# A change to a kernel

A Trainium2 kernel in raw Bass. Each change is traced through the code before it is run; then its result is given, and at the end why.

## The inputs

From the reference program:

~~~python
D_MODEL = 1024
BATCH = 1
SEQ = 256
DEPTH = 2
POOL_GROUPS = 4
POOL_GROUP_DIM = 64
POOL_WINDOWS = (2, 4, 8, 16)
D_POOL = POOL_GROUPS * POOL_GROUP_DIM
D_CONV = 256
CONV_WIDTH = 31
N_HEADS = 8
N_KV_HEADS = 2
HEAD_DIM = 64
D_ATTN = N_HEADS * HEAD_DIM
D_KV = N_KV_HEADS * HEAD_DIM
IDX_HEADS = 8
IDX_DIM = 64
TOPK_MAX = 256
Q_BLOCK = 128
ROPE_THETA = 10000.0
N_BRANCH = 3
IN_SIZES = (D_POOL, 2 * D_CONV, D_ATTN, D_KV, D_KV, IDX_HEADS * IDX_DIM, IDX_DIM, IDX_HEADS, N_BRANCH * D_MODEL)
D_IN = sum(IN_SIZES)
D_FF = 2816
FFN_CONV_WIDTH = 3
LN_EPS = 1e-5
DEEPNORM_ALPHA = (2 * DEPTH) ** 0.25
DEEPNORM_BETA = (8 * DEPTH) ** -0.25
DEPTH_2 = 4
GRID_W = 64
CTX_LEN = 256
N_MIXERS = 3
MIX_WIDTH = D_MODEL
A_HEADS = 16
A_KV_HEADS = 4
A_GROUP = A_HEADS // A_KV_HEADS
A_IN = A_HEADS * HEAD_DIM + 2 * A_KV_HEADS * HEAD_DIM + MIX_WIDTH
B_HEADS = MIX_WIDTH // HEAD_DIM
WIN_H = 8
WIN_W = 16
B_IN = 3 * B_HEADS * HEAD_DIM + MIX_WIDTH
C_V_DIM = 2 * HEAD_DIM
def setup_inputs(seed=0):
    out = dict(first_inputs(seed))
    for name, value in second_inputs(seed + 1).items():
        if name != "x":
            out[name + "_2"] = value
    return out
def setup_inputs(seed=0):
    import zlib
    import numpy as np
    out = dict(_drawn_inputs(seed))
    spreads = {}
    factors = {'b_in': 5.788,
     'conv_dw_b': 7.286,
     'conv_ln_g': 8.0,
     'conv_ln_b': 8.0,
     'ffn_dw_b': 6.487,
     'norm_g_2': 8.0,
     'ada_b_2': 7.906,
     'a_q_g_2': 8.0,
     'a_k_g_2': 8.0,
     'b_q_g_2': 8.0,
     'b_k_g_2': 8.0,
     'b_rpb_2': 8.0,
     'c_q_g_2': 8.0,
     'c_k_g_2': 8.0,
     'c_lam_q1_2': 64.0,
     'c_lam_k1_2': 64.0,
     'c_lam_q2_2': 7.067,
     'c_lam_k2_2': 8.0,
     'c_subln_g_2': 8.0}
    for name, (base, spread) in spreads.items():
        noise = np.random.default_rng([zlib.crc32(name.encode()), seed]).standard_normal(out[name].shape)
        drawn = base * np.exp(spread * noise) if base else spread * noise
        out[name] = __import__('jax').numpy.asarray(drawn.astype(out[name].dtype))
    for name, factor in factors.items():
        out[name] = (out[name] * factor).astype(out[name].dtype)
    return out
~~~

## The kernel

This version passes the check below. Parts that the changes do not touch are left out, as marked.

~~~python
from contextlib import ExitStack
import math
import concourse.bass as bass
import numpy as np
from concourse import mybir
P = 128
D = 1024
KC = D // P
T = 256
C = 256
N2 = T + C
DEPTH = 2
DEPTH2 = 4
HD = 64
# ... lines 15 to 17 left out
D_FF = 2816
FC = D_FF // P
NG = 3 * KC
TOPK = 64
ALPHA = (2 * DEPTH) ** 0.25
LN_EPS = 1e-5
# ... lines 24 to 27 left out
GRID_W = 64
# ... lines 29 to 32 left out
FILL = [2, 2, 2, 2, 2]
# ... lines 34 to 48 left out
def const_layout():
    at, out = 0, {}
    def put(name, w):
        nonlocal at
        out[name] = (at, w)
        at += w
# ... lines 55 to 71 left out
CL, NC_COLS = const_layout()
N_TILES = DEPTH * (5 + 1 + 4 + 2 + 5 + NG + KC + KC + 2 * FC + FC) + DEPTH2 * 24 + sum(
    2 * n_kv_chunks(k) + 3 * KC for k in KINDS)
def tile_plan():
    plan, at = "", {}
    def put(name, l, kinds):
# ... lines 78 to 93 stand in the diff
        put("v", L, "R" * nk)
        put("k", L, "P" * nk)
        put("qz", L, "PP" * KC)
        put("last", L, "RRRR" * FILL_SLOT[L])
        put("w_out", L, "P" * KC)
    assert len(plan) == N_TILES
    return plan, at
PLAN, AT = tile_plan()
SPLIT_NO = np.cumsum([k != "R" for k in PLAN]) - 1
def build_program(nc, wall, consts, pos, x_in, ctx_in, nbias, y_out):
    F = mybir.dt.float32
# ... lines 105 to 109 left out
    with ExitStack() as stack:
# ... lines 111 to 125 left out
        x2 = sb("x2", [P, KC, N2])
# ... lines 127 to 131 left out
        g_hi = split_buffer("g_hi", [KC, T], 0)
        g_lo = split_buffer("g_lo", [KC, T], 2048)
# ... lines 134 to 147 left out
        d1 = sb("d1", [P, KC, T])
        sq = sb("sq", [P, 4, N2])
        sq8 = sq[:, :, :].rearrange("p a (b t) -> p (a b) t", b=2)
        rstd = sb("rstd", [P, N2])
        sc_c = sb("sc_c", [P, 2 * KC])
        th_c = sb("th_c", [P, 2 * KC])
        ada = sb("ada", [P, DEPTH2, 24, 2])
        mod = sb("mod", [P, KC, 2])
        raw = sb("raw", [P, 2, N2])
        shf = sb("shf", [P, 2, N2])
        rot = sb("rot", [P, 2, N2])
        pt = sb("pt", [P, 2, N2])
        pr = sb("pr", [P, 3, N2])
# ... lines 161 to 169 left out
        qT = d1[:, 4:8, :].rearrange("p (s a) t -> p s (a t)", s=2)
        W1 = TAPS - 1 + T
        cpad = r1f[:, 0:2 * W1].rearrange("p (j t) -> p j t", j=2)
# ... lines 173 to 179 stand in the diff
        relu = raw[:, :, 0:384]
        e1 = shf[:, :, 0:384]
        yev = pt
        mev = rot
        fst = d1[:, 0:6, :]
        posi, ki32 = d1[:, 5, :].bitcast(I32), d1[:, 6, :].bitcast(I32)
# ... lines 186 to 200 left out
        sbk = [psum(f"score{i}") for i in range(2)]
        tb = psum("tbank")
        ob = psum("obank")
        st = psum("stat")
        def cc(name, i=0, n=1):
            o, _ = CL[name]
            return cst[:, o + i:o + i + n]
        def cw(name):
            o, w = CL[name]
            return cst[:, o:o + w]
# ... lines 211 to 217 stand in the diff
            s_ready s_relu relu_used score_ready s_max exp_done t_ready t_read o_ready o_read oT_ready
            y_evac y_gated merged_ready mix_evac mix_used ff_evac ff_conv ff_tanh ff_ready
            k_sq ss_ready rk_ready q_sq qss_ready qss_read rq_ready z_evac zs_ready gated_ready comb_ready
            oss_ready ors_ready osb_ready nb_used v_ready k_used lam_sum lam_exp gs_ready yo_evac yo_used st_read""".split()
        S = {n: sem(n) for n in names}
# ... lines 223 to 234 left out
        def units(kind, need_ctx):
            tiles = (0, 1, 2) if need_ctx else (0, 1)
# ... lines 237 to 249 left out
        def rbase(L):
            return 10 * DEPTH + kbase(L) + KC * L
# ... lines 252 to 254 left out
            return KC * len(units(KINDS[L], L < DEPTH2 - 1))
        def ebase(L):
# ... lines 257 to 263 stand in the diff
            if s < 16 * DEPTH:
                l, i = s // 16, s % 16
# ... lines 266 to 269 left out
            else:
                eng.wait_ge(S["exp_done"], s - 16 * DEPTH + 8 * DEPTH + 1)
        @block.sync
        def _(sp):
# ... lines 274 to 278 left out
            sp.dma_start(x2[:, :, T:N2], ctx_in).then_inc(S["ctx_in"], 16)
# ... lines 280 to 287 left out
            for m in range(0, KC, 2):
                sp.wait_ge(S["x2_ready"], (DEPTH2 - 1) * KC + m + 2)
                sp.dma_start(y_out[:, m:m + 2, :], x2[:, m:m + 2, 0:T]).then_inc(S["out_done"], 16)
            sp.wait_ge(S["out_done"], 16 * KC // 2)
        @block.tensor
        def _(pe):
            n = dict(tile=0, g=0, s=0, t=0, o=0, h=0, ada=0)
            c_vec = sc_c[:, :].rearrange("p (k v) -> p k v", v=2)
            def tile(after=0):
                t = n["tile"] + after
# ... lines 298 to 303 stand in the diff
            def tile_done(ins):
                t = n["tile"]
                ins.then_inc(slot_used[t % RING] if PLAN[t] == "R" else S["split_done"], 1)
                n["tile"] += 1
# ... lines 308 to 311 left out
            def bank():
                g = n["g"]
                if g >= 3:
# ... lines 315 to 329 stand in the diff
                    pass
            def h_wait(k):
                pe.wait_ge(S["h_ready"], (n["h"] - 1) * KC + k + 1)
            def ada_row():
                out = bank()
                for j in range(4):
                    w = tile()
                    for k in range(KC):
                        ins = pe.matmul(out[0:2, j * P:(j + 1) * P], c_vec[:, k, :], w[:, k, :],
                                        start=(k == 0), stop=(k == KC - 1))
                        if k < KC - 1:
                            yield
                    tile_done(ins)
                    yield
            def ada_columns():
                r = n["ada"]
                n["ada"] += 1
# ... lines 347 to 362 stand in the diff
                        pe.wait_ge(S["consts_in"], 16)
                    if i:
                        pe.wait_ge(S["r_ready"], (i - 1) * KC + m + 1)
                    ins = pe.matmul(st[:, 0:T], cw("ones_d"), r1[:, m, :], start=(m == 0), stop=(m == KC - 1))
# ... lines 367 to 384 stand in the diff
                for t in range(2):
                    for k in range(KC):
                        ins = pe.matmul(out[:, t * P:(t + 1) * P], x2[:, k, t * P:(t + 1) * P], w[:, k, :],
# ... lines 388 to 464 left out
                for m in range(KC):
# ... lines 466 to 474 left out
                    out = bank()
# ... lines 476 to 479 left out
                    tile_done(ins)
# ... lines 481 to 490 stand in the diff
                        slot = m * FC + k
                        if m == 0:
                            pe.wait_ge(S["ff_ready"], l * FC + k + 1)
                        if slot % KC == 0:
                            w = tile()
# ... lines 496 to 502 stand in the diff
            def transpose_bank(src, blocks):
                if n["t"]:
                    pe.wait_ge(S["t_read"], n["t"])
                for j in range(blocks):
                    ins = pe.transpose(tb[:, j * P:(j + 1) * P], src(j), ident)
                ins.then_inc(S["t_ready"], 1)
                n["t"] += 1
            def block2(L):
# ... lines 511 to 513 left out
                for m in range(KC):
                    pe.wait_ge(S["x2_sq"], L * KC + m + 1)
                    ins = pe.matmul(st[:, :], cw("ones_d"), sq[:, m % 4, :], start=(m == 0), stop=(m == KC - 1))
                    ins.then_inc(S["sq_summed"], 1)
# ... lines 518 to 521 left out
                def ones_head(j):
# ... lines 523 to 525 left out
                    pe.matmul(st[:, :], cw("ones_head"), sq[:, j % 2, :], start=True, stop=True).then_inc(S["ss_ready"], 1)
                pe.wait_ge(S["h_full"], (6 + L) * KC)
# ... lines 528 to 538 left out
                for j in range(nk):
                    run(chunk(h(N2), N2, h_wait if j == 0 else None))
# ... lines 541 to 654 left out
                for m in range(2):
                    if m == 0:
                        pe.wait_ge(S["gated_split"], (L + 1) * KC)
# ... lines 658 to 666 stand in the diff
        @block.scalar
        def _(act):
            n = dict(tile=0, g=0, step=0, ada=0, row=0, hi=0)
            def seq(ins):
# ... lines 671 to 679 stand in the diff
                        act.wait_ge(slot_used[t % RING], t // RING + 1)
                    else:
                        act.wait_ge(S["split_done"], int(SPLIT_NO[t]) + 1)
                n["g"] += 1
                return gb[(n["g"] - 1) % 3]
            def hi_parts(last):
                while n["hi"] <= min(last, N_TILES - 1):
                    t = n["hi"]
                    n["hi"] += 1
                    if PLAN[t] != "R":
                        q = int(SPLIT_NO[t])
                        act.wait_ge(wslot[t % RING], 16 * (t // RING + 1))
                        if q >= SPLITS:
                            act.wait_ge(S["split_done"], q - SPLITS + 1)
# ... lines 694 to 700 stand in the diff
            def ada_columns_out():
                r = n["ada"]
                n["ada"] += 1
                act.wait_ge(S["ada_col"], r + 1)
                b = op(0)
# ... lines 706 to 737 stand in the diff
                    act.activation(raw[:, R % 2, 0:T], b[:, 0:T], ACT.Identity, bias=cc(name, j)).then_inc(S["raw_ready"], 1)
                    act.wait_ge(S["raw_ready"], R + 1)
                    act.sem_inc(S["bank_read"], 1)
# ... lines 741 to 746 stand in the diff
                act.sem_inc(S["vw_evac"], 1)
                for j in range(2):
                    b = op()
                    seq(act.activation(zt[:, j, 0:T], b[:, 0:T], ACT.Identity, bias=half[:, l, 2 * j:2 * j + 1], scale=0.5))
                    act.sem_inc(S["bank_read"], 1)
                    b = op()
                    seq(act.activation(zt[:, j, T:2 * T], b[:, 0:T], ACT.Tanh, bias=half[:, l, 2 * j + 1:2 * j + 2], scale=0.5))
                    act.sem_inc(S["bank_read"], 1)
                    act.sem_inc(S["conv_ab"], 1)
                for j in range(2):
                    b = op()
                    seq(act.activation(upool[:, j, 16:16 + T], b[:, 0:T], ACT.Identity, bias=cc(f"b_pool{l}", j)))
                    act.sem_inc(S["bank_read"], 1)
                act.sem_inc(S["pool_in"], 1)
# ... lines 761 to 763 left out
                for i in range(NG):
                    if i < 8:
# ... lines 766 to 770 left out
                        act.activation(relu[:, i % 2, :], sbk[i % 2][:, 0:384], ACT.Relu).then_inc(S["s_relu"], 1)
# ... lines 772 to 780 left out
                    act.activation(gates[:, i, :], b[:, 0:T], ACT.Tanh, bias=half[:, l, 4 + i:5 + i], scale=0.5)\
                        .then_inc(S["bank_read"], 1)
# ... lines 783 to 792 left out
                    if i == 10:
# ... lines 794 to 796 left out
                        act.activation(zh[:, 0, 0:T], rstd[:, 0:T], ACT.Square).then_inc(S["crstd"], 1)
# ... lines 798 to 803 left out
                for m in range(KC):
# ... lines 805 to 808 left out
                    act.activation(yev[:, m % 2, :], b[:, :], ACT.Copy, scale=0.5).then_inc(S["bank_read"], 1)
                    n["g"] += 1
                    b = gb[(n["g"] - 1) % 3]
                    seq(act.activation(mev[:, m % 2, 0:T], b[:, 0:T], ACT.Copy, scale=0.5))
                    act.sem_inc(S["bank_read"], 1)
                    act.sem_inc(S["y_evac"], 1)
                for m in range(KC):
# ... lines 816 to 837 stand in the diff
                    act.wait_ge(S["ff_ready"], J - 1)
                act.activation(sbk[J % 2][:, 0:T], fst[:, 2 * (J % 3), :], ACT.Tanh, scale=0.5).then_inc(S["ff_tanh"], 1)
            def residual_chunk(l, which, m, tiles):
                M = (2 * l + which) * KC + m
                b = op(tiles)
                if M >= 2:
                    act.wait_ge(S["r_ready"], M - 1)
                seq(act.activation(pt[:, m % 2, 0:T], b[:, 0:T], ACT.Copy))
                act.sem_inc(S["bank_read"], 1)
                act.sem_inc(S["mix_evac"], 1)
            def block2(L):
# ... lines 849 to 854 left out
                for m in range(KC):
                    if L == 0:
                        act.wait_ge(S["h_full"], 4 * KC + m + 1)
                        act.wait_ge(S["ctx_in"], 16)
                    else:
                        act.wait_ge(S["x2_ready"], (L - 1) * KC + m + 1)
                    if m >= 4:
                        act.wait_ge(S["sq_summed"], L * KC + m - 3)
                    act.activation(sq[:, m % 4, :], x2[:, m, :], ACT.Square).then_inc(S["x2_sq"], 1)
                act.wait_ge(S["sq_summed"], (L + 1) * KC)
                seq(act.activation(lnv, st[:, :], ACT.Ln, bias=EPC[:, 1:2]))
                seq(act.activation(rstd[:, :], lnv, ACT.Exp, scale=-0.5))
                act.activation(zh[:, 0, :], rstd[:, :], ACT.Square).then_inc(S["rstd_ready"], 1)
                for m in range(KC):
                    act.wait_ge(S["normed"], (5 + L) * KC + m + 1)
                    act.activation(h2[:, m, 0:T], h2[:, m, 0:T], ACT.Identity, bias=ada[:, L, m, 0:1], scale=mod[:, m, 0:1])\
                        .then_inc(S["h_full"], 1)
                for _ in range(FILL_RMS[L]):
                    ada_row_out()
                act.wait_ge(S["h_full"], (6 + L) * KC)
                for m in range(KC):
                    act.wait_ge(S["h_ctx"], L * KC + m + 1)
                    act.activation(h_hi[:, m, :], h2[:, m, :], ACT.Copy).then_inc(S["h_hi_ready"], 1)
                def evac_qk(R, dst_sq, gain, signal, N):
# ... lines 879 to 882 left out
                    act.activation(raw[:, R % 2, 0:N], b[:, 0:N], ACT.Identity, scale=gain).then_inc(S["raw_ready"], 1)
                    act.wait_ge(S["raw_ready"], R + 1)
                    act.sem_inc(S["bank_read"], 1)
                    act.sem_inc(signal, 1)
                def rk(j):
# ... lines 888 to 893 left out
                    act.activation(zh[:, j % 2, :], zt[:, j % 2, :], ACT.Square).then_inc(S["rk_ready"], 1)
                for j in range(nk):
                    b = op()
                    seq(act.activation(vv[:, :, j * P:(j + 1) * P], b[:, :].rearrange("p (t n) -> p t n", t=4), ACT.Copy))
                    act.sem_inc(S["bank_read"], 1)
                    act.sem_inc(S["v_ready"], 1)
# ... lines 900 to 908 left out
                def evac_z(c):
# ... lines 910 to 915 left out
                    act.sem_inc(S["bank_read"], 1)
                    act.sem_inc(S["z_evac"], 1)
# ... lines 918 to 950 left out
                for m in range(KC):
                    b = op()
                    M = L * KC + m
                    if M >= 2:
                        act.wait_ge(S["x2_ready"], M - 1)
                    if need_ctx:
                        act.activation(rot[:, m % 2, T:N2], b[:, T:N2], ACT.Copy, scale=ada[:, L, 16 + m, 1:2])
                    seq(act.activation(rot[:, m % 2, 0:T], b[:, 0:T], ACT.Copy, scale=ada[:, L, 16 + m, 0:1]))
                    act.sem_inc(S["bank_read"], 1)
                    act.sem_inc(S["yo_evac"], 1)
            act.wait_ge(S["rope_args"], 1)
            act.activation(cos1, d1[:, 0, :], ACT.Sin)
            act.activation(sin1, d1[:, 1, :], ACT.Sin).then_inc(S["rope_tab"], 1)
# ... lines 964 to 972 stand in the diff
        def _(dve):
            n = dict(step=0, t=0, o=0, h=0, lo=0)
            def split_to(last):
                lo_parts(dve, "D", last, n)
            def seq(ins):
                n["step"] += 1
                ins.then_inc(S["dve_step"], 1)
                dve.wait_ge(S["dve_step"], n["step"])
            def refine(y, y2, mean_sq, scale, eps, read=None):
                x = zs[:, 0, 0:y.shape[1]]
                ins = dve.tensor_scalar(x, mean_sq, scale, eps, ALU.mult, ALU.add)
                seq(ins)
                if read:
                    dve.sem_inc(S[read], 1)
                seq(dve.scalar_tensor_tensor(y2, y2, -0.5, x, ALU.mult, ALU.mult))
                seq(dve.scalar_tensor_tensor(y, y2, 1.5, y, ALU.add, ALU.mult))
            def layer_norm(i, g_name, b_name=None):
                dve.wait_ge(S["mean_ready"], i + 1)
# ... lines 991 to 1010 stand in the diff
                    dve.wait_ge(S["sin_mul"], turned(R) - 1)
                dve.stream_shuffle(shf[:, R % 2, 0:N], raw[:, R % 2, 0:N], [(i + 16) % 32 for i in range(32)]).then_inc(S["shuffled"], 1)
                seq(dve.tensor_tensor(dst, raw[:, R % 2, 0:N], cos, ALU.mult))
                dve.sem_inc(S["raw_used"], 1)
            def rope_end(R, N, dst, scale=None):
# ... lines 1016 to 1024 left out
            def block1(l):
                seq(dve.memset(cpad[:, :, 0:TAPS - 1], 0.0))
                dve.memset(upool[:, :, 0:16], 0.0).then_inc(S["pads"], 1)
                first = AT["heads", l]
# ... lines 1029 to 1044 left out
                for i in range(NG):
# ... lines 1046 to 1073 left out
                    if i == 9:
# ... lines 1075 to 1077 left out
                        dve.tensor_tensor(cacc[:, 1, :], cacc[:, 1, :], st[:, 0:T], ALU.subtract).then_inc(S["conv_centred"], 1)
# ... lines 1079 to 1097 left out
                    if 0 <= u - 1 < 8:
# ... lines 1099 to 1103 left out
                        dve.tensor_copy(pt[:, v % 2, 0:384], tb[:, 0:384]).then_inc(S["t_read"], 1)
# ... lines 1105 to 1124 left out
                for half_ in range(2):
                    dve.wait_ge(S["t_ready"], n["t"] + 1)
                    seq(dve.tensor_copy(oT1[:, 2 * half_:2 * half_ + 2, :], tb[:, :].rearrange("p (c t) -> p c t", c=2)))
                    dve.sem_inc(S["t_read"], 1)
                    n["t"] += 1
                dve.sem_inc(S["oT_ready"], 1)
# ... lines 1131 to 1144 left out
                for j in range(FC):
                    J = l * FC + j
                    for v in range(2):
# ... lines 1148 to 1154 left out
                        dve.sem_inc(S["bank_read"], 1)
                        if v == 0:
                            dve.sem_inc(S["ff_conv"], 1)
# ... lines 1158 to 1163 left out
            def ff_gate(l, J, j):
# ... lines 1165 to 1171 left out
                dve.tensor_tensor(ff_lo[:, j, :], ff, ff_hi[:, j, :].bitcast(F), ALU.subtract).then_inc(S["ff_ready"], 1)
            def residual(l, which, m):
                M = (2 * l + which) * KC + m
                split_to((AT["down", l] + (m * FC + FC - 1) // KC if which else AT["w_o", l] + m) + AHEAD)
                dve.wait_ge(S["h_full"], (2 * l + which + 1) * KC)
                dve.wait_ge(S["mix_evac"], M + 1)
                dve.scalar_tensor_tensor(r1[:, m, :], x2[:, m, 0:T], ALPHA, pt[:, m % 2, 0:T], ALU.mult, ALU.add).then_inc(S["r_ready"], 1)
            def block2(L):
# ... lines 1180 to 1184 left out
                bias = cst[:, CL["ada_b"][0] + 24 * L:CL["ada_b"][0] + 24 * L + 24]
                dve.wait_ge(S["ada_evac"], 6 * L + 4)
# ... lines 1187 to 1191 left out
                dve.wait_ge(S["rstd_ready"], 5 + L + 1)
                refine(rstd[:, :], zh[:, 0, :], st[:, :], 1.0, EPS)
                for m in range(KC):
                    dve.tensor_tensor(h2[:, m, :], x2[:, m, :], rstd[:, :], ALU.mult).then_inc(S["normed"], 1)
                for m in range(KC):
                    dve.wait_ge(S["h_hi_ready"], n["h"] * KC + m + 1)
                    dve.tensor_tensor(h_lo[:, m, :], h2[:, m, :], h_hi[:, m, :].bitcast(F), ALU.subtract).then_inc(S["h_ready"], 1)
# ... lines 1199 to 1212 left out
                for j in range(nk):
                    R = rbase(L) + j
# ... lines 1215 to 1235 left out
                def biggest(c, u):
# ... lines 1237 to 1245 left out
                    if kind == "B" and t < 2:
# ... lines 1247 to 1252 left out
                        if t == 1:
                            dve.sem_inc(S["nb_used"], 1)
# ... lines 1255 to 1280 left out
                def group(c, u):
# ... lines 1282 to 1291 left out
                    dve.tensor_copy(pt[:, g % 2, :], tb[:, :]).then_inc(S["t_read"], 1)
                    n["t"] += 1
                def output(c, u):
# ... lines 1295 to 1313 left out
                    if u == NU - 1:
                        if kind == "C":
                            output_squares(c)
                        else:
                            dve.sem_inc(S["osb_ready"], 1)
# ... lines 1319 to 1336 left out
                def gate_out(c):
# ... lines 1338 to 1341 left out
                    dve.sem_inc(S["t_read"], 1)
                    dve.sem_inc(S["gated_ready"], 1)
                def place(c):
                    return (c + nk) % KC
                def split_gated(c):
                    x = gated[:, place(c), 0:NQ]
                    seq(dve.tensor_copy(h_hi[:, c, 0:NQ], x))
                    dve.tensor_tensor(h_lo[:, c, 0:NQ], x, h_hi[:, c, 0:NQ].bitcast(F), ALU.subtract).then_inc(S["gated_split"], 1)
# ... lines 1350 to 1389 left out
                for m in range(KC):
                    dve.wait_ge(S["yo_evac"], L * KC + m + 1)
                    dve.tensor_tensor(x2[:, m, 0:NQ], x2[:, m, 0:NQ], rot[:, m % 2, 0:NQ], ALU.add).then_inc(S["x2_ready"], 1)
# ... lines 1393 to 1416 left out
            dve.sem_inc(S["rope_args"], 1)
# ... lines 1418 to 1423 left out
            dve.sem_inc(S["lam_sum"], 1)
            seq(dve.tensor_scalar(GS, cc("subln"), 0.5 * (1 - LAMBDA_INIT), None, ALU.mult))
            dve.wait_ge(S["lam_exp"], 1)
            seq(dve.tensor_tensor(LAM[:, 4:5], LAM[:, 3:4], LAM[:, 2:3], ALU.subtract))
# ... lines 1428 to 1430 left out
            dve.tensor_scalar(sc_c[:, :], sc_c[:, :], 0.5, None, ALU.mult).then_inc(S["c_ready"], 1)
            dve.wait_ge(S["rope_tab"], 1)
# ... lines 1433 to 1438 stand in the diff
            for L in range(DEPTH2):
                block2(L)
        @block.gpsimd
        def _(pool):
            n = dict(step=0, lo=0)
            def seq(ins):
                n["step"] += 1
                ins.then_inc(S["pool_step"], 1)
                pool.wait_ge(S["pool_step"], n["step"])
            def sin_mul(R, N, sin):
                pool.wait_ge(S["shuffled"], turned(R) + 1)
                if R >= 2:
                    pool.wait_ge(S["roped"], R - 1)
# ... lines 1452 to 1461 stand in the diff
                u = upool
                a, b = ptmp[:, 0, :], ptmp[:, 1, :]
# ... lines 1464 to 1485 left out
                        yield
                seq(pool.tensor_tensor(pmix[:, 0, :], pmix[:, 0, :], u[:, 0, 16:E], ALU.subtract))
# ... lines 1488 to 1494 stand in the diff
                seq(pool.tensor_tensor(v1, pt[:, 0, 0:272], cw(f"vwi_b{l}"), ALU.add))
                pool.tensor_scalar(wi, v1[:, 2 * P:2 * P + 16], (HD * 8) ** -0.5, None, ALU.mult).then_inc(S["v1_ready"], 1)
                sums = window_sums(l)
                for j in range(5, 10):
                    split_to(AT["heads", l] + 12 + j - 5 + AHEAD)
# ... lines 1500 to 1508 left out
                for m in range(KC):
# ... lines 1510 to 1512 left out
                    seq(pool.tensor_tensor(x, x, zh[:, m % 2, 0:T], ALU.add))
# ... lines 1514 to 1520 stand in the diff
                nk = n_kv_chunks(kind)
# ... lines 1522 to 1528 left out
                if kind == "B":
                    pool.wait_ge(S["h_full"], 6 * KC)
                    for head in range(4):
                        load_bias(head)
                for m in range(KC):
                    pool.wait_ge(S["normed"], (5 + L) * KC + m + 1)
                    pool.tensor_scalar(h2[:, m, T:N2], h2[:, m, T:N2], mod[:, m, 1:2], ada[:, L, m, 1:2], ALU.mult, ALU.add).then_inc(S["h_ctx"], 1)
# ... lines 1536 to 1549 left out
                def z_side(c):
# ... lines 1551 to 1555 left out
                    pool.tensor_tensor(zs[:, c % 2, 0:NQ], zs[:, c % 2, 0:NQ], zh[:, c % 2, 0:NQ], ALU.add).then_inc(S["zs_ready"], 1)
# ... lines 1557 to 1591 left out
def pack_weights(a):
    tiles = []
    ada = [a["ada_w_2"][L][:, m * P:(m + 1) * P] for L in range(DEPTH2) for m in range(24)]
# ... lines 1595 to 1601 stand in the diff
        w = a["w_in"][l]
# ... lines 1603 to 1608 stand in the diff
                tiles.append(w_tile(w[:, OFF_CONV + o + j * P:OFF_CONV + o + (j + 1) * P]))
        for j in range(2):
            tiles.append(w_tile(w[:, OFF_POOL + j * P:OFF_POOL + (j + 1) * P]))
        tiles.append(w_tile(w[:, OFF_K + two]))
        for c in range(4):
            tiles.append(w_tile(w[:, OFF_Q + q1[c]]))
        for i in range(NG):
            tiles.append(w_tile(w[:, OFF_G + i * P:OFF_G + (i + 1) * P]))
        rows = np.concatenate(head_cols(PAIRS1))
        for m in range(KC):
            s = slice(m * P, (m + 1) * P)
# ... lines 1620 to 1634 stand in the diff
        w = a[f"{kind.lower()}_w_in_2"][seen[kind]]
# ... lines 1636 to 1647 left out
        rows = np.concatenate(cols)
# ... lines 1649 to 1663 left out
def pack_consts(a):
    out = np.zeros((P, NC_COLS), np.float32)
    def put(name, v):
        o, w = CL[name]
        v = np.asarray(v)
        out[:, o:o + w] = v.reshape(v.shape[0], -1) if v.ndim > 1 else np.broadcast_to(v.reshape(P, 1) if v.size == P and w == 1 else v, (P, w))
    put("ident", np.eye(P)); put("ones_d", np.full((P, P), 1 / D)); put("ones_c", np.full((P, P), 1 / 256))
    heads = np.kron(np.eye(2), np.ones((HD, HD)))
# ... lines 1672 to 1723 left out
def pack_neighbour_bias(rpb):
    t = np.arange(T)
    row, col = t // GRID_W, t % GRID_W
# ... lines 1727 to 1753 left out
~~~

## The check

Each version is built for the chip and then run in the instruction-level simulator with its race detector on. The run must end, and the outputs must be finite and agree with the reference within bounds. A version can fail by a data race, a semaphore race, a deadlock, NaN or inf, wrong values, a read of memory that it has not written, or a refusal by the build. The simulator fills memory that was never written with NaN and refuses most reads of bytes that still belong to an earlier tile. The race detector takes semaphore waits and drains, with what follows from them, as order. Queue order serves between TensorE's matmuls and transposes, except in the row-tile case below; on another engine it does not order a compute instruction's write after an earlier compute instruction's read, whatever the distance. It also counts as data races, when nothing orders them, two engines on one PSUM bank and 32-partition quadrant, reads included; two matmuls from different row tiles of one tiling mode into one bank and quadrant; and two Pool instructions in which different Q7 cores both read or both write the same 16 partitions, the cores being counted from each operand's start partition. A wait on an engine's compute instruction covers its earlier compute instructions. Most reads of SBUF or PSUM bytes last written under another tensor's name are refused, padding included.

## Change 1, to the kernel above

~~~diff
--- before.py
+++ after.py
@@ -78,16 +78,19 @@
         nonlocal plan
         at[name, l] = len(plan)
         plan += kinds
-    put("ln", 0, "RRRR" * FILL[0])
+    def after_norm(i, name, l, kinds):
+        nonlocal plan
+        plan += kinds[:2] + "RRRR" * FILL[i]
+        at[name, l] = len(plan) - 2
+        plan += kinds[2:]
     for l in range(DEPTH):
-        put("heads", l, "DDDDD" + "R" + "D" * 11)
+        after_norm(2 * l, "heads", l, "DDDDD" + "R" + "D" * 11)
         put("gates", l, "P" * NG)
         put("out", l, "R" * KC)
         put("w_o", l, "D" * KC)
-        put("ln", 1 + 2 * l, "RRRR" * FILL[1 + 2 * l])
-        put("up", l, "PP" * FC)
+        after_norm(1 + 2 * l, "up", l, "PP" * FC)
         put("down", l, "D" * FC)
-        put("ln", 2 + 2 * l, "RRRR" * FILL[2 + 2 * l])
+    put("ln", 2 * DEPTH, "RRRR" * FILL[2 * DEPTH])
     for L, kind in enumerate(KINDS):
         nk = n_kv_chunks(kind)
         put("rms", L, "RRRR" * FILL_RMS[L])
@@ -173,7 +176,6 @@
         cacc = r1f[:, 576:576 + 2 * T].rearrange("p (j t) -> p j t", j=2)
         upool = r1f[:, 1100:1100 + 2 * (16 + T)].rearrange("p (j t) -> p j t", j=2)
         ypool, yconv, oT1 = d1[:, 0:2, :], d1[:, 2:4, :], d1[:, 4:8, :]
-        ada_rows = shf
         pmix = zs[:, :, 0:T]
         ptmp = zh[:, :, 0:272]
         score = eb[:, 0, 0:384]; amask = eb[:, 1, 0:384]
@@ -211,7 +213,7 @@
         ident = cw("ident")
         names = """ss_used pads consts_in pos_in x_in ctx_in bias_in0 bias_in1 bias_in2 bias_in3 out_done
             hi_ready split_done h_hi_ready h_full h_ctx ada_gate gated_split bank_read act_step dve_step pool_step dve_setup pool_setup rope_args rope_tab c_tanh c_ready half_ready
-            mean_ready centred squared var_ready sq_summed rstd_ready normed h_ready r_ready x2_ready x2_sq ada_evac ada_row ada_col
+            mean_ready centred squared var_ready var_read sq_summed rstd_ready normed h_ready r_ready x2_ready x2_sq ada_evac ada_row ada_col
             raw_ready shuffled sin_mul roped raw_used vw_evac v1_ready
             conv_ab conv_in conv_done cmean conv_centred csq cvar crstd conv_n conv_t yconv_ready
             pool_in pool_mixed pool_mm ypool_ready
@@ -257,7 +259,12 @@
             return 8 * DEPTH + sum(n_units(i) for i in range(L))
         def up_bank(l, i):
             before = 2 * FILL[0] + l * (17 + NG + 2 * KC + KC + 2 * FILL[1] + 2 * FC + KC + 2 * FILL[2])
-            return (before + 17 + NG + 2 * KC + KC + 2 * FILL[1 + 2 * l] + i) % 3
+            rows = FILL[1 + 2 * l] * (1 if i < 3 else 2)
+            return (before + 17 + NG + 2 * KC + KC + rows + i) % 3
+        def ada_rows(r):
+            return (pr[:, 1:3, :] if r < sum(FILL) else shf)[0:2, r % 2, :]
+        def nrm(m):
+            return (sbk[0], sbk[1], tb, st)[m % 4][:, (m // 4) * T:(m // 4) * T + T]
         def wait_scores_read(eng, s):
             if s < 0:
                 return
@@ -298,6 +305,8 @@
                 if PLAN[t] == "R":
                     pe.wait_ge(wslot[t % RING], 16 * (t // RING + 1))
                     return ring[:, t % RING, :, :]
+                return split_tile(t)
+            def split_tile(t):
                 pe.wait_ge(slot_used[t % RING], t // RING + 1)
                 q = int(SPLIT_NO[t]) % SPLITS
                 return w_hi[:, q, :, :], w_lo[:, q, :, :]
@@ -315,15 +324,18 @@
                     pe.wait_ge(S["bank_read"], g - 2)
                 n["g"] += 1
                 return gb[g % 3]
-            def chunk(rhs, N, wait=None):
-                w, out = tile(), bank()
+            def chunk(rhs, N, wait=None, at=None):
+                w, out = tile() if at is None else split_tile(at), bank()
                 for k in range(KC):
                     if wait:
                         wait(k)
                     ins = product(out[:, 0:N], w, k, rhs(k), k == 0, k == KC - 1)
                     if k < KC - 1:
                         yield
-                tile_done(ins)
+                if at is None:
+                    tile_done(ins)
+                else:
+                    ins.then_inc(S["split_done"], 1)
                 yield
             def run(gen):
                 for _ in gen:
@@ -347,16 +359,17 @@
                 out = bank()
                 pe.wait_ge(S["ada_row"], r + 1)
                 for j in range(4):
-                    ins = pe.transpose(out[:, 2 * j:2 * j + 2], ada_rows[0:2, r % 2, j * P:(j + 1) * P], ident[0:2, 0:2])
+                    ins = pe.transpose(out[:, 2 * j:2 * j + 2], ada_rows(r)[:, j * P:(j + 1) * P], ident[0:2, 0:2])
                 ins.then_inc(S["ada_col"], 1)
-            def fill(rows):
-                for r in range(rows):
-                    run(ada_row())
-                    if r:
-                        ada_columns()
-                if rows:
-                    ada_columns()
-            def layer_norm(i):
+            def layer_norm(i, first=None):
+                h = lambda k: (g_hi[:, k, :], g_lo[:, k, :])
+                at = n["tile"]
+                if first:
+                    n["tile"] += 2
+                ada = (_ for r in range(FILL[i]) for _ in ada_row())
+                def ada_part(steps):
+                    for _ in range(steps):
+                        next(ada, None)
                 for m in range(KC):
                     if i == 0 and m == 0:
                         pe.wait_ge(S["x_in"], 16)
@@ -367,18 +380,31 @@
                 ins.then_inc(S["mean_ready"], 1)
                 if i == 0:
                     pe.wait_ge(S["c_ready"], 1)
-                fill(1)
+                ada_part(KC)
                 for m in range(KC):
                     pe.wait_ge(S["squared"], i * KC + m + 1)
                     ins = pe.matmul(ob[:, 0:T], cw("ones_d"), sq8[:, m, :], start=(m == 0), stop=(m == KC - 1))
-                ins.then_inc(S["var_ready"], 1)
-                fill(FILL[i] - 1)
-                if i < 2 * DEPTH:
-                    n["h"] += 1
+                    if m == KC - 1:
+                        ins.then_inc(S["var_ready"], 1)
+                    ada_part(1)
+                if not first:
+                    run(ada)
+                    for _ in range(FILL[i]):
+                        ada_columns()
+                    return
+                n["h"] += 1
+                ada_part(3 * KC)
+                for _ in chunk(h, T, h_wait, at):
+                    ada_part(3)
+                run(ada)
+                run(chunk(h, T, None, at + 1))
+                run(chunk(h, T))
+                for _ in range(FILL[i]):
+                    ada_columns()
             def block1(l):
                 h = lambda k: (g_hi[:, k, :], g_lo[:, k, :])
-                run(chunk(h, T, h_wait))
-                for _ in range(4):
+                layer_norm(2 * l, True)
+                for _ in range(2):
                     run(chunk(h, T))
                 w, out = tile(), bank()
                 pe.wait_ge(S["h_full"], (2 * l + 1) * KC)
@@ -481,10 +507,10 @@
                 for m in range(KC):
                     run(chunk(lambda k: (m_hi[:, k, :], m_lo[:, k, :]), T,
                               (lambda k: pe.wait_ge(S["merged_ready"], l * KC + k + 1)) if m == 0 else None))
-                layer_norm(1 + 2 * l)
-                for j in range(2 * FC):
+                layer_norm(1 + 2 * l, True)
+                for j in range(3, 2 * FC):
                     assert n["g"] % 3 == up_bank(l, j)
-                    run(chunk(h, T, h_wait if j == 0 else None))
+                    run(chunk(h, T))
                 for m in range(KC):
                     out = bank()
                     for k in range(FC):
@@ -496,7 +522,6 @@
                         ins = product(out[:, 0:T], w, slot % KC, (ff_hi[:, k, :], ff_lo[:, k, :]), k == 0, k == FC - 1)
                         if slot % KC == KC - 1:
                             tile_done(ins)
-                layer_norm(2 + 2 * l)
             def index_or_exp_free(s):
                 if s >= 2:
                     wait_scores_read(pe, s - 2)
@@ -658,9 +683,9 @@
                     tile_done(product(out[m][:, 0:NQ], w[m], k, (h_hi[:, k, 0:NQ], h_lo[:, k, 0:NQ]), False, True))
                 for m in range(2, KC):
                     run(chunk(h(NQ), NQ))
-            layer_norm(0)
             for l in range(DEPTH):
                 block1(l)
+            layer_norm(2 * DEPTH)
             for L in range(DEPTH2):
                 block2(L)
             assert n["tile"] == N_TILES
@@ -671,9 +696,11 @@
                 n["step"] += 1
                 ins.then_inc(S["act_step"], 1)
                 act.wait_ge(S["act_step"], n["step"])
-            def op(tiles=1):
+            def op(tiles=1, at=None):
                 n["tile"] += tiles
-                if tiles:
+                if at is not None:
+                    act.wait_ge(S["split_done"], int(SPLIT_NO[at]) + 1)
+                elif tiles:
                     hi_parts(n["tile"] - 1 + AHEAD)
                     t = n["tile"] - 1
                     if PLAN[t] == "R":
@@ -694,7 +721,7 @@
                         act.activation(w_hi[:, q % SPLITS, :, :], ring[:, t % RING, :, :], ACT.Copy).then_inc(S["hi_ready"], 1)
             def ada_row_out():
                 b = op(4)
-                seq(act.activation(ada_rows[0:2, n["row"] % 2, :], b[0:2, :], ACT.Copy))
+                seq(act.activation(ada_rows(n["row"]), b[0:2, :], ACT.Copy))
                 act.sem_inc(S["bank_read"], 1)
                 act.sem_inc(S["ada_row"], 1)
                 n["row"] += 1
@@ -706,32 +733,42 @@
                 seq(act.activation(ada[:, :, :, :].rearrange("p l m v -> p (l m v)")[:, r * 8:(r + 1) * 8], b[:, 0:8], ACT.Copy))
                 act.sem_inc(S["bank_read"], 1)
                 act.sem_inc(S["ada_evac"], 1)
-            def fill(rows):
-                for r in range(rows):
-                    ada_row_out()
-                    if r:
-                        ada_columns_out()
-                if rows:
+            def ada_columns_all(rows):
+                act.wait_ge(S["bank_read"], n["g"])
+                for _ in range(rows):
                     ada_columns_out()
-            def layer_norm(i, b_name):
+            def layer_norm(i, b_name, first=True):
+                act.preload_act_table_set("natural_log_exp_and_others")
+                if first:
+                    n["tile"] += 2
+                    hi_parts(n["tile"] - 1)
                 for m in range(KC):
                     act.wait_ge(S["centred"], i * KC + m + 1)
                     act.activation(sq8[:, m, :], d1[:, m, :], ACT.Square).then_inc(S["squared"], 1)
-                fill(1)
                 act.wait_ge(S["var_ready"], i + 1)
                 seq(act.activation(lnv[:, 0:T], ob[:, 0:T], ACT.Ln, bias=EPC[:, 0:1]))
+                act.sem_inc(S["var_read"], 1)
                 seq(act.activation(rstd[:, 0:T], lnv[:, 0:T], ACT.Exp, scale=-0.5))
                 act.activation(zh[:, 0, 0:T], rstd[:, 0:T], ACT.Square).then_inc(S["rstd_ready"], 1)
-                fill(FILL[i] - 1)
                 for m in range(KC):
                     act.wait_ge(S["normed"], i * KC + m + 1)
-                    if i < 2 * DEPTH:
-                        act.activation(g_hi[:, m, :], d1[:, m, :], ACT.Identity, bias=cc(b_name, m)).then_inc(S["h_hi_ready"], 1)
+                    if first:
+                        act.activation(g_hi[:, m, :], nrm(m), ACT.Identity, bias=cc(b_name, m)).then_inc(S["h_hi_ready"], 1)
                     else:
                         act.activation(x2[:, m, 0:T], d1[:, m, :], ACT.Identity, bias=cc(b_name, m)).then_inc(S["h_full"], 1)
+                for _ in range(FILL[i]):
+                    ada_row_out()
+                if first:
+                    act.wait_ge(S["h_ready"], (i + 1) * KC)
+                    for m in range(KC):
+                        act.activation(x2[:, m, 0:T], nrm(m), ACT.Identity, bias=cc(b_name, m)).then_inc(S["h_full"], 1)
+                else:
+                    ada_columns_all(FILL[i])
             def block1(l):
+                layer_norm(2 * l, f"ln2_b{l - 1}" if l else "ln_in_b")
+                early = n["tile"] - 2 - 4 * FILL[2 * l]
                 def plain(name, j, k):
-                    b = op()
+                    b = op(0, early + k) if k < 2 else op()
                     R = 10 * l + k
                     if R >= 2:
                         act.wait_ge(S["raw_used"], R - 1)
@@ -741,6 +778,8 @@
                 plain(f"b_ki{l}", 0, 0)
                 for j in range(4):
                     plain(f"b_qi{l}", j, 1 + j)
+                    if j == 1:
+                        ada_columns_all(FILL[2 * l])
                 b = op()
                 seq(act.activation(pt[:, 0, 0:272], b[:, 0:272], ACT.Copy))
                 act.sem_inc(S["bank_read"], 1)
@@ -816,22 +855,24 @@
                     residual_chunk(l, 0, m, 1)
                 layer_norm(1 + 2 * l, f"ln1_b{l}")
                 act.wait_ge(S["h_full"], (2 * l + 2) * KC)
+                early = n["tile"] - 2 - 4 * FILL[1 + 2 * l]
                 for j in range(FC):
                     J = l * FC + j
                     for v in range(2):
-                        b = op()
+                        b = op(0, early + v) if j == 0 else op()
                         e = 2 * (J % 3) + v
                         if J >= 3:
                             act.wait_ge(S["ff_ready"], J - 2)
                         act.activation(fst[:, e, :], b[:, 0:T], ACT.Identity, bias=cc(f"ffn_b{l}", v * FC + j),
                                        scale=cc(f"ffn_w{l}", 3 * (v * FC + j) + 2)).then_inc(S["ff_evac"], 1)
+                        if j == 1 and v == 0:
+                            ada_columns_all(FILL[1 + 2 * l])
                     if j:
                         ff_tanh(J - 1)
                 ff_tanh(l * FC + FC - 1)
                 base = n["tile"]
                 for m in range(KC):
                     residual_chunk(l, 1, m, (m * FC + FC - 1) // KC + 1 - (n["tile"] - base))
-                layer_norm(2 + 2 * l, f"ln2_b{l}")
             def ff_tanh(J):
                 act.wait_ge(S["ff_conv"], J + 1)
                 if J >= 2:
@@ -964,9 +1005,9 @@
             act.wait_ge(S["lam_sum"], 1)
             act.activation(LAM[:, 2:4], LAM[:, 0:2], ACT.Exp).then_inc(S["lam_exp"], 1)
             act.activation(th_c[:, :], cw("c"), ACT.Tanh, scale=0.5).then_inc(S["c_tanh"], 1)
-            layer_norm(0, "ln_in_b")
             for l in range(DEPTH):
                 block1(l)
+            layer_norm(2 * DEPTH, f"ln2_b{DEPTH - 1}", False)
             for L in range(DEPTH2):
                 block2(L)
         @block.vector
@@ -991,20 +1032,23 @@
                 for m in range(KC):
                     dve.tensor_tensor(d1[:, m, :], r1[:, m, :], st[:, 0:T], ALU.subtract).then_inc(S["centred"], 1)
                 dve.wait_ge(S["centred"], (i + 1) * KC)
-                dve.wait_ge(S["squared"], (i + 1) * KC)
+                dve.wait_ge(S["var_read"], i + 1)
+                x, rs = st[:, 0:T], ob[:, T:2 * T]
+                seq(dve.tensor_scalar(x, ob[:, 0:T], LN_EPS, None, ALU.add))
                 dve.wait_ge(S["rstd_ready"], i + 1)
-                refine(rstd[:, 0:T], zh[:, 0, 0:T], ob[:, 0:T], 1.0, LN_EPS)
-                for m in range(KC):
-                    dve.scalar_tensor_tensor(d1[:, m, :], d1[:, m, :], cc(g_name, m), rstd[:, 0:T], ALU.mult, ALU.mult)\
-                        .then_inc(S["normed"], 1)
-                if b_name is None:
-                    return
-                split_to(AT["ln", i] + 4 * FILL[i] + 1)
-                for m in range(KC):
+                seq(dve.scalar_tensor_tensor(x, zh[:, 0, 0:T], -0.5, x, ALU.mult, ALU.mult))
+                seq(dve.scalar_tensor_tensor(rs, x, 1.5, rstd[:, 0:T], ALU.add, ALU.mult))
+                def low(m):
                     dve.wait_ge(S["h_hi_ready"], n["h"] * KC + m + 1)
-                    dve.scalar_tensor_tensor(g_lo[:, m, :], d1[:, m, :], cc(b_name, m), g_hi[:, m, :].bitcast(F), ALU.add, ALU.subtract)\
+                    dve.scalar_tensor_tensor(g_lo[:, m, :], nrm(m), cc(b_name, m), g_hi[:, m, :].bitcast(F), ALU.add, ALU.subtract)\
                         .then_inc(S["h_ready"], 1)
-                n["h"] += 1
+                for m in range(KC):
+                    dve.scalar_tensor_tensor(nrm(m) if b_name else d1[:, m, :], d1[:, m, :], cc(g_name, m), rs, ALU.mult, ALU.mult).then_inc(S["normed"], 1)
+                    if b_name and m:
+                        low(m - 1)
+                if b_name:
+                    low(KC - 1)
+                    n["h"] += 1
             def rope_start(R, N, cos, dst):
                 dve.wait_ge(S["raw_ready"], R + 1)
                 if turned(R) >= 2:
@@ -1433,6 +1477,7 @@
             dve.wait_ge(S["x_in"], 16)
             seq(dve.tensor_scalar(sin1, sin1, cc("rope_sign"), None, ALU.mult))
             dve.sem_inc(S["dve_setup"], 1)
+            split_to(1)
             layer_norm(0, "ln_in_g", "ln_in_b")
             for l in range(DEPTH):
                 block1(l)
@@ -1452,10 +1497,6 @@
                 pool.tensor_tensor(rot[:, R % 2, 0:N], shf[:, R % 2, 0:N], sin, ALU.mult).then_inc(S["sin_mul"], 1)
             def split_to(last):
                 lo_parts(pool, "P", last, n)
-            def stream(i, b_name):
-                for m in range(KC):
-                    pool.wait_ge(S["normed"], i * KC + m + 1)
-                    pool.tensor_scalar(x2[:, m, 0:T], d1[:, m, :], cc(b_name, m), None, ALU.add).then_inc(S["h_full"], 1)
             def window_sums(l):
                 pool.wait_ge(S["pool_in"], l + 1)
                 pool.wait_ge(S["pads"], l + 1)
@@ -1488,7 +1529,6 @@
                 yield
                 pool.tensor_tensor(pmix[:, 1, :], pmix[:, 1, :], u[:, 1, 16:E], ALU.subtract).then_inc(S["pool_mixed"], 1)
             def block1(l):
-                stream(2 * l, f"ln2_b{l - 1}" if l else "ln_in_b")
                 for j in range(5):
                     sin_mul(10 * l + j, T, sin1)
                 pool.wait_ge(S["vw_evac"], l + 1)
@@ -1514,7 +1554,6 @@
                     seq(pool.tensor_tensor(x, x, zh[:, m % 2, T:2 * T], ALU.add))
                     seq(pool.tensor_copy(m_hi[:, m, :], x))
                     pool.tensor_tensor(m_lo[:, m, :], x, m_hi[:, m, :].bitcast(F), ALU.subtract).then_inc(S["merged_ready"], 1)
-                stream(2 * l + 1, f"ln1_b{l}")
                 split_to(AT["down", l])
             def block2(L):
                 kind, need_ctx = KINDS[L], L < DEPTH2 - 1
@@ -1595,7 +1634,6 @@
     def fill(n):
         for _ in range(n):
             tiles.append(w_tile(ada.pop(0)))
-    fill(4 * FILL[0])
     q1 = head_cols(PAIRS1, ROPE_ORDER)
     two = np.concatenate([ROPE_ORDER, HD + ROPE_ORDER])
     for l in range(DEPTH):
@@ -1603,6 +1641,8 @@
         tiles.append(w_tile(w[:, OFF_KI + np.concatenate([ROPE_ORDER, ROPE_ORDER])]))
         for c in range(4):
             tiles.append(w_tile(w[:, OFF_QI + c * P + two]))
+            if c == 0:
+                fill(4 * FILL[2 * l])
         tiles.append(w_tile(w[:, OFF_V:OFF_V + P]))
         for j in range(2):
             for o in (0, 256):
@@ -1620,15 +1660,16 @@
             tiles.append(w_tile(np.concatenate([a["w_pool_out"][l][:, s], a["w_conv_out"][l][:, s], a["w_attn_out"][l][rows][:, s]])))
         for m in range(KC):
             tiles.append(w_tile(a["w_o"][l][:, m * P:(m + 1) * P]))
-        fill(4 * FILL[1 + 2 * l])
         for j in range(FC):
             for v in range(2):
                 o = v * D_FF + j * P
                 tiles.append(w_tile(a["w_up"][l][:, o:o + P]))
+            if j == 0:
+                fill(4 * FILL[1 + 2 * l])
         wd = a["w_down"][l].reshape(FC, P, KC, P).transpose(2, 0, 1, 3).reshape(KC * FC, P, P)
         for t in range(FC):
             tiles.append(wd[t * KC:(t + 1) * KC].transpose(1, 0, 2).reshape(P, KC * P))
-        fill(4 * FILL[2 + 2 * l])
+    fill(4 * FILL[2 * DEPTH])
     seen = {"A": 0, "B": 0, "C": 0}
     for L, kind in enumerate(KINDS):
         fill(4 * FILL_RMS[L])
~~~

### Trace

1. Hunks in order.
- `tile_plan`: the first two tiles of "heads" and "up" precede the `RRRR` ada tiles; `AT` becomes `len(plan) - 2`.
- The alias `ada_rows = shf` goes. It becomes `ada_rows(r)`, in `pr[:, 1:3]` for r < 10, else `shf`.
- New semaphore `var_read`; new `nrm(m)` in banks `sbk[0], sbk[1], tb, st`; `up_bank` is changed.
- PE: `split_tile`, `chunk(at=)`, and interleaved ada rows with columns after the third chunk. The norm after the FFN moves into the next `block1`, and the last one behind the loop.
- ACT: `op(at=)`, `ada_columns_all`, a table preload, and x2 written from `nrm`.
- DVE: Newton step in `st` and `ob`, `low(m)` interleaved, and `split_to(1)` at start.
- Pool: `stream` removed. `pack_weights`: reordered.

2. Tile order. Packing emits KI, QI0, eight ada tiles, QI1 and so on; the up part emits j=0 v=0, v=1, then eight. The plan gives DD, 8 R, D... and PP, 8 R, P.... With base b, `AT` = b+8, so `AT`+2 = b+10, the third head tile. The last fill of eight sits under "ln", 4. The total is unchanged. These agree.

3. PE banks. With first bank G, `ada_row` has 4·8 = 32 steps. `ada_part(KC)` gives 8, the var loop 8 more, and `ada_part(3 * KC)` brings 40, so row 0 holds G and row 1 has opened G+1. The early chunk takes G+2 and 8·3 further steps reach 64. Then at+1 takes G+3, the third G+4, columns G+5 and G+6. ACT does two `ada_row_out`, `plain` k=0, 1, 2, then the columns. In the FFN it does (0,0), (0,1), (1,0), then the columns. Same order. `up_bank` adds 2 rows for i<3 and 4 for i≥3; i=3 gives 2+3+2 = 7 from G, which is where PE stands.

4. Can the bank waits lock? G+3 needs row 0 read. ACT reads it right after the eight `g_hi` writes, before `act.wait_ge(S["h_ready"], (i + 1) * KC)`, so the read does not wait on G+3. Row 0's `op(4)` calls `hi_parts` up to b+5+`AHEAD`, row 1's up to b+9+`AHEAD`. The latter's last split number is Q+1+`AHEAD`, needing `split_done` of Q+2+`AHEAD`-`SPLITS`. With `AHEAD` < `SPLITS`, at most Q+1 is asked. The early chunk delivers that from bank G+2 without any read of row 0. No cycle; the two constants themselves are left out.

5. Who makes the low parts of the early tiles? For i=0 both are D and `split_to(1)` runs on DVE; ACT's `hi_parts(n["tile"] - 1)` = `hi_parts(1)` feeds it. For l=1, DVE's residual m=7 goes to `AT["down"]`+21+`AHEAD`, and b is down+22, so b is split for any `AHEAD` ≥ 1. A possible remaining b+1 falls to the `block1` splits, whose lines are left out. For "up" the tiles are P, and Pool's `split_to(AT["down", l])` follows the merge loop without `stream` in front. ACT waits with `SPLIT_NO[at]`+1 while PE increments `split_done` in the order b, b+1, b+10, so the numbers match.

6. PSUM collisions in the norm. DVE runs nrm0, nrm1, low0, nrm2, low1, nrm3, low2, nrm4. Before nrm4 (bank `sbk[0]`), low2 has waited for `h_hi_ready` 3, so ACT has finished nrm0 to nrm2; ACT may be on nrm3 in `st`. In general ACT is at m-1 while DVE writes m, a neighbouring bank of four. low(m-1) waits for ACT's read of m-1, and ACT's next read is m. At the end nrm7 shares `st` with nrm3, which low3 has already waited for. ACT's later x2 reads wait for all `h_ready`, when DVE has finished with these banks.

7. `ob` and `st` in the Newton step. ACT reads `ob` for Ln and then increments `var_read` after `seq`; DVE waits for it before `tensor_scalar(x, ob...)`. ACT waited for `var_ready`, so PE has finished too. `st` was read by the eight centred subtractions, and DVE waits for `centred` before overwriting. The seq on the two following instructions covers nrm3 over x. No instruction has two PSUM tensor inputs, which the Trainium skill's PSUM page says would read the second as zeros: x goes with `zh`, x with `rstd`, `rs` with `d1`, nrm with `g_hi`. All writes are fp32.

8. Next users of the four banks. In `block1` PE waits `h_full` (2l+1)·KC at the V/W tile, before scores, transposes and `st`. In the FFN ACT waits `h_full` (2l+2)·KC before it writes `sbk` in `ff_tanh`; that also orders its own reads. The next mean matmuls into `st` wait for `r_ready`, which DVE raises only after `h_full`. Earlier users reach DVE's writes through `ff_ready` or `merged_ready`, the projection and `mix_evac`.

9. Dropped `squared` wait. DVE overwrites `d1` in place only for i=4. `rstd_ready` comes from ACT's compute instruction after its squares, and a wait on an engine's compute instruction covers its earlier compute instructions. When `d1` is later rewritten by DVE in `block1`, low7's `h_hi_ready` implies the `normed` waits, hence that DVE's reads are complete.

10. Are `pr` rows overwritten while columns are pending? ACT writes two rows in slots 0 and 1; `ada_columns_out` waits `ada_col` before any later row. Row 10 is the first in `shf`, as in the old place. In the FFN, `ff_tanh(0)` comes after the columns, so gating work cannot precede the transposes. Aliases in lines 161 to 169 and rope destinations in `block1` are left out; nothing printed writes `pr[:, 1:3]` there. PE reads just the two partitions ACT wrote.

11. `act.wait_ge(S["bank_read"], n["g"])` in the FFN. At j=1, v=0 it asks DVE to have read that chunk's bank. DVE needs `ff_evac`, already raised; its gating of J=0 needs the later tanh, so it must follow both v of j=1, as in the ACT order. After the columns DVE's next increment needs the next `ff_evac`, so the increments of two engines stay ordered.

12. Pool without `stream`. `h_full` now comes from ACT alone, 8 per norm: 32 after four, 40 after i=4, which `4 * KC + m + 1` expects. x2 was last read before `r_ready`, and ACT's write follows the norm. Pool's first `sin_mul` waits for `shuffled`. PE's `n["h"]` increases for i<4 only; DVE's likewise through `b_name`.

13. Forecast. No fault was found. The riskiest access is DVE's write of `nrm(4)` beside ACT's reads, closed by `dve.wait_ge(S["h_hi_ready"], n["h"] * KC + m + 1)` in `low`. Among what remains unseen are aliases of `pr`, `AHEAD` and `SPLITS`; the set of the preload call does contain both exp and ln according to the Trainium skill's ScalarE page. A pass is expected.

Verdict before the run: it passes the check (chance of passing: 82 in 100).

### Result

The version passed the check. It also gave the right result on a Trainium2 chip.

## Why change 1 passed

A near version failed with a data race:

~~~text
PsumBankConflict: PSUM bank conflict (core 0): Activation READ(score0) and the earlier DVE WRITE(score0) both use PSUM bank 3, partitions 0-31, and nothing orders them: the earlier instruction is DVE instruction #1125 and engine Activation is only synchronized with DVE instructions through #1121.
[cut]
~~~

From that version to this one:

~~~diff
--- before.py
+++ after.py
@@ -756,5 +756,5 @@
                         act.activation(g_hi[:, m, :], nrm(m), ACT.Identity, bias=cc(b_name, m)).then_inc(S["h_hi_ready"], 1)
                     else:
-                        act.activation(x2[:, m, 0:T], nrm(m), ACT.Identity, bias=cc(b_name, m)).then_inc(S["h_full"], 1)
+                        act.activation(x2[:, m, 0:T], d1[:, m, :], ACT.Identity, bias=cc(b_name, m)).then_inc(S["h_full"], 1)
                 for _ in range(FILL[i]):
                     ada_row_out()
@@ -1044,5 +1044,5 @@
                         .then_inc(S["h_ready"], 1)
                 for m in range(KC):
-                    dve.scalar_tensor_tensor(nrm(m), d1[:, m, :], cc(g_name, m), rs, ALU.mult, ALU.mult).then_inc(S["normed"], 1)
+                    dve.scalar_tensor_tensor(nrm(m) if b_name else d1[:, m, :], d1[:, m, :], cc(g_name, m), rs, ALU.mult, ALU.mult).then_inc(S["normed"], 1)
                     if b_name and m:
                         low(m - 1)
~~~

The riskiest place is reuse of four PSUM banks for eight chunks. `nrm(m)` picks a bank by `m % 4`, so chunks 0 and 4 share `sbk[0]`. ACT's wait on `normed` orders only its read after DVE's write of that chunk; it does not hold DVE back.

For norms 0 to 3 the interleaved `low(m - 1)` does that. Before DVE writes `nrm(4)`, `low(2)` has waited for the third `h_hi_ready` of this norm, so ACT has read chunks 0 to 2 and can at most be on chunk 3, in `st`.

Norm 4 has no `b_name`, so `low` is skipped and nothing paces DVE. The passing version therefore writes `nrm(m) if b_name else d1[:, m, :]`, and ACT reads `d1` there: SBUF, a separate chunk each time, ordered by `normed`.

The near version wrote and read `nrm(m)` in norm 4 as well. Its message names an ACT read and a DVE write on `score0`, DVE #1125 against synchronization through #1121. Four instructions apart fits `nrm(4)` against ACT's read of `nrm(0)`; the pairing is likely, since the message names no lines. The deciding rule, that two engines on one bank and quadrant need an order even for different columns, comes from the message and the check, and the Trainium skill's PSUM page gives the same hazard on the chip.

The trace in hindsight. Step 6 decided it: the count for `nrm(4)`, with `low(2)` waiting for `h_hi_ready` 3, is right, but it holds only where `low` runs. Step 9 noted that `d1` is overwritten in place "only for i=4" without asking why norm 4 stays out of PSUM here, where no `low` paces DVE; missing that pacing is the fault of the near version, so the reasons are incomplete. Steps 4, 5, 8, 10 and 11 rested partly on left-out lines (`AHEAD`, `SPLITS`, aliases of `pr`, DVE's FFN and split calls). The pass settles those doubts for this version in the simulator; the chip's right result is a separate run.

To carry over. When a change rotates chunks through a few PSUM banks between two engines, check each call variant for the wait that holds the writer behind the reader, especially the variant that skips the step containing that wait.
